# A change to a kernel

A Trainium2 kernel in raw Bass. Each change is traced through the code before it is run; then its result is given, and at the end why.

## The inputs

From the reference program:

~~~python
D_MODEL = 1024
BATCH = 1
SEQ = 1024
DEPTH = 2
D_MIX = D_MODEL
EPS = 1e-5
ATTN_HEADS = 4
ATTN_QK_DIM = 64
ATTN_V_DIM = 2 * ATTN_QK_DIM
ATTN_WIDTH = ATTN_HEADS * ATTN_V_DIM
Q_BLOCK = 128
ROPE_THETA = 500000.0
ROT_DIM = ATTN_QK_DIM // 4
SC_WIDTH = 256
SC_CONV = 3
SSD_HEADS = 4
SSD_HEAD_DIM = 64
SSD_WIDTH = SSD_HEADS * SSD_HEAD_DIM
SSD_GROUPS = 2
SSD_STATE = 128
SSD_HEADS_PER_GROUP = SSD_HEADS // SSD_GROUPS
SSD_CONV = 3
SSD_CHUNK = 128
SSD_XBC = SSD_WIDTH + 2 * SSD_GROUPS * SSD_STATE
D_FF = 2816
FFN_CONV = 3
Q_COLS = ATTN_HEADS * 2 * ATTN_QK_DIM
K_COLS = Q_COLS
V_COLS = ATTN_WIDTH
_SEG = [Q_COLS, K_COLS, V_COLS, SC_WIDTH, SC_WIDTH, SC_WIDTH, SSD_WIDTH, SSD_XBC, SSD_HEADS, SSD_HEADS]
SPLITS = [int(v) for v in np.cumsum(_SEG)[:-1]]
IN_COLS = int(sum(_SEG))
kernel_name = "hymba_style_bidir_diffattn_shortconv_ssd"
F32 = jnp.float32
~~~

The reference program's inputs, by name, type and shape:

~~~text
x: float32 [1, 1024, 1024]
positions: int32 [1, 1024]
norm_mix_g: float32 [2, 1024]
w_in: float32 [2, 1024, 3336]
lam_q1: float32 [2, 64]
lam_k1: float32 [2, 64]
lam_q2: float32 [2, 64]
lam_k2: float32 [2, 64]
subln_g: float32 [2, 128]
sc_conv_w: float32 [2, 3, 256]
ssd_conv_w: float32 [2, 3, 768]
ssd_conv_b: float32 [2, 768]
ssd_dt_bias: float32 [2, 2, 4]
ssd_a_log: float32 [2, 2, 4]
ssd_d: float32 [2, 4]
ssd_norm_g: float32 [2, 256]
w_out: float32 [2, 1024, 1024]
norm_ffn_g: float32 [2, 1024]
w_up: float32 [2, 1024, 5632]
ffn_conv_w: float32 [2, 3, 5632]
ffn_conv_b: float32 [2, 5632]
w_down: float32 [2, 2816, 1024]
final_norm_g: float32 [1024]
~~~

## The kernel

This version passes the check below. Parts that the changes do not touch are left out, as marked.

~~~python
import math
from contextlib import ExitStack
import numpy as np
import concourse.bass as bass
from concourse import mybir
F32 = mybir.dt.float32
F32R = mybir.dt.float32r
I32 = mybir.dt.int32
ALU = mybir.AluOpType
ACT = mybir.ActivationFunctionType
AX_X = mybir.AxisListType.X
P = 128
HALF = 512
EPS = 1e-5
ROPE_THETA = 500000.0
RING = 6
RAW = 3
# ... lines 18 to 21 left out
def build(nc, x, positions, norm_mix_g, w_in, lam_q1, lam_k1, lam_q2, lam_k2, subln_g, sc_conv_w,
          ssd_conv_w, ssd_conv_b, ssd_dt_bias, ssd_a_log, ssd_d, ssd_norm_g, w_out,
          norm_ffn_g, w_up, ffn_conv_w, ffn_conv_b, w_down, final_norm_g, out):
    _, S, D = x.shape
    L = w_in.shape[0]
    KT = D // P
    TB = S // P
    DQK = lam_q1.shape[1]
    DV = subln_g.shape[1]
    HEADS = 4
    ROT = DQK // 4
    R2 = ROT // 2
    HC = 2 * HEADS
    SCW = sc_conv_w.shape[2]
    SCT = SCW // P
    SSDW = ssd_norm_g.shape[1]
    XT = SSDW // P
    XBCT = ssd_conv_w.shape[2] // P
    NH = ssd_d.shape[1]
    FF = w_down.shape[1]
    FT = FF // P
    CH = 2
    NCH = FT // CH
    assert (S, D, DQK, DV, KT, TB, SCT, XT, XBCT, NH) == (1024, 1024, 64, 128, 8, 8, 2, 2, 6, 4)
    assert FT % CH == 0
    COL_Q, COL_K, COL_V, COL_SC = 0, HC * DQK, 2 * HC * DQK, 2 * HC * DQK + HEADS * DV
    COL_Z = COL_SC + 3 * SCW
    COL_XBC = COL_Z + SSDW
    COL_DT = COL_XBC + XBCT * P
# ... lines 51 to 56 stand in the diff
    DT_PANELS = (0, 1, 3, 4)
    F0_PANELS = (2, 5)
    P_F = 4
    P_G = P_F + 2 * len(F_TILES)
    P_OUT = P_G + KT * len(GROUPS)
    P_UP0 = P_OUT + 2 * KT
# ... lines 63 to 66 left out
    PANELS = P_DN + DNN
# ... lines 68 to 72 left out
    C_XW = C_G2 + KT
    C_XB = C_XW + 3 * XBCT
    C_SW = C_XB + XBCT
    C_NG = C_SW + 3 * SCT
    C_SUB = C_NG + XT
# ... lines 78 to 80 left out
    C_D = C_DTB + 2 * NH
# ... lines 82 to 84 left out
    LAM_INIT = [0.8 - 0.6 * math.exp(-0.3 * l) for l in range(L)]
    with ExitStack() as ctx:
        def sb(name, shape, dt=F32):
            return ctx.enter_context(nc.sbuf_tensor(name, shape, dt))
# ... lines 89 to 94 left out
        whi = [sb(f"whi{i}", [P, HALF], F32R) for i in range(RING)]
        wlo = [sb(f"wlo{i}", [P, HALF], F32R) for i in range(RING)]
        ident = sb("ident", [P, P])
        identr = sb("identr", [P, P], F32R)
        ones = sb("ones", [P, P])
        upto = sb("upto", [P, P])
        downto = sb("downto", [P, P])
        capf = sb("capf", [P, P])
        capb = sb("capb", [P, P])
        prm = sb("prm", [P, L, NPRM])
# ... lines 105 to 111 stand in the diff
        nmax = sb("nmax", [P, 2, 2])
# ... lines 113 to 119 stand in the diff
            def at(name, offset, shape, dt=F32):
                n = 4
# ... lines 122 to 126 left out
        h_at = region(base_h, 2 * KT * S * 4)
        a_at = region(base_a, 74 * KB)
        slab_a = sb("slab_a", [P, base_a - nc.sbuf_base + 74 * KB], mybir.dt.uint8)
        ahi = h_at("ahi", 0, [P, KT, S], F32R)
# ... lines 131 to 137 stand in the diff
        yc = a_at("yc", 48 * KB, [P, SCT, S])
# ... lines 139 to 148 stand in the diff
        seg = a_at("seg", 40 * KB, [P, 2, NH, P])
        erow = a_at("erow", 44 * KB, [P, 2, NH, P])
        xb_tok = [a_at(f"xb_tok{i}", (64 + 2 * i) * KB, [P, 4 * P]) for i in range(2)]
# ... lines 152 to 158 stand in the diff
        sqs = a_at("sqs", 40 * KB, [P, XT, S])
        acc = a_at("acc", 64 * KB, [P, S])
# ... lines 161 to 179 left out
        ps = ctx.enter_context(nc.psum_tensor("ps", [P, 8, HALF], F32))
        def pair(u):
            k = u % 4
            return ps[:, 2 * k:2 * k + 2, :].rearrange("p b n -> p (b n)")
        def pair(k):
            return ps[:, 2 * k:2 * k + 2, :].rearrange("p b n -> p (b n)")
        def half(k, h):
            return ps[:, 2 * k + h, :]
        class Count:
            def __init__(self, name, n, credit=0):
                self.sem, self.n, self.credit = ctx.enter_context(nc.semaphore(name)), n, credit
            def until(self, l, k):
                return l * self.n + k + self.credit
        s_raw = [sem(f"raw_loaded{i}") for i in range(RAW)]
        s_split = Count("panels_split", PANELS, RAW)
        s_hi = Count("panels_hi", PANELS)
        s_panel = Count("panels_used", PANELS, RING)
# ... lines 197 to 199 left out
        s_const = sem("constants_made")
# ... lines 201 to 263 left out
        s_g = Count("group_bank_ready", (TB - 1) * len(GROUPS))
        s_ge = Count("group_rows_stored", TB * len(GROUPS))
# ... lines 266 to 268 left out
        s_kl = Count("k_lo_ready", TB)
        s_kt = Count("k_transposed", TB)
        s_ks = Count("k_stack_ready", TB)
        ITS = HEADS * TB
        s_qh = Count("q_hi_split", ITS)
        s_ql = Count("q_lo_split", ITS)
        s_qt = Count("q_transposed", ITS, 2)
        s_qs = Count("q_stack_ready", ITS, 1)
        s_s = Count("scores_ready", 2 * ITS, 4)
        s_mx = Count("maxima_ready", 2 * ITS)
        s_e = Count("exps_ready", 2 * ITS, 2)
        s_rl = Count("sum_reciprocals_ready", ITS)
        s_cc = Count("mix_factor_ready", ITS)
        s_w = Count("weights_mixed", ITS, 2)
        s_wt = Count("weights_transposed", ITS, 2)
        s_we = Count("weights_key_major", ITS, 1)
# ... lines 285 to 293 stand in the diff
        s_res = Count("residual_added", KT)
        s_mr = Count("mlp_tile_scaled", 2 * FT)
# ... lines 296 to 300 left out
        s_mh = Count("mlp_hi_ready", FT)
        s_ml = Count("mlp_lo_ready", FT)
# ... lines 303 to 311 stand in the diff
                    period(hd, j + LAST)
            for j in range(TB):
                period(HEADS - 1, j + LAST)
        def exists(hd, j):
            return not isinstance(hd, int) or 0 <= hd * TB + j < ITS
        def hi_of(act, l, p, i=None, width=HALF):
            at = p if i is None else p + i * STEP
            loads = p // RAW + 1 if i is None else p // RAW + 1 + i * (STEP // RAW)
            act.wait_ge(s_raw[p % RAW], (l * (PANELS // RAW) + loads) * 16)
            act.wait_ge(s_panel.sem, s_panel.until(l, at - RING + 1))
            nc.scalar.activation(whi[p % RING][:, 0:width], raw[p % RAW][:, 0:width], ACT.Copy).then_inc(s_hi.sem, 1)
# ... lines 323 to 347 left out
        def _(sp):
# ... lines 349 to 375 left out
            w_out_t = w_out.rearrange("l (k p) n -> l p k n", p=P)
            w_up_t = w_up.rearrange("l (k p) n -> l p k n", p=P)
            def load(l, dst, src, p, i=None, also=False):
                sp.wait_ge(s_split.sem, s_split.until(l, (p if i is None else p + i * STEP) - RAW + 1 + also))
                sp.dma_start(dst, src).then_inc(s_raw[p % RAW], 16)
            def one(ap, l):
                return ap[bass.ds(l, 1)].rearrange("l p k n -> (l p) k n")
            def dt_slot(p):
                return raw[p % RAW][:, 0:16].rearrange("p (k n) -> p k n", n=8)
            def tiles_slot(p):
                return raw[p % RAW][:, :].rearrange("p (k c) -> p k c", c=P)
# ... lines 387 to 389 left out
            def load_dn(l, q, p, chunk, i=None):
                src = w_down[bass.ds(l, 1), bass.ds(chunk * (CH * P) + (q % CH) * P, P),
                             (q // CH) * HALF:(q // CH + 1) * HALF].rearrange("l p n -> (l p) n")
                load(l, raw[p % RAW][:, :], src, p, i)
            with nc.sync.Fori(0, L) as l:
# ... lines 395 to 407 left out
                for n, (_, col) in enumerate(GROUPS):
                    for k in range(KT):
                        p = P_G + KT * n + k
                        dst = raw[p % RAW][:, :].rearrange("p (k n) -> p k n", k=1)
                        src = one(w_in_t[:, :, k:k + 1, col:col + HALF], l)
                        if col == k == 0:
                            sp.dma_start(dst, src).then_inc(s_raw[p % RAW], 16)
                            continue
                        load(l, dst, src, p, also=GROUPS[(n + 1) % len(GROUPS)][1] == 0 and k == KT - 1)
# ... lines 417 to 423 stand in the diff
                    for q in range(UPN):
                        load_up(l, q, P_BODY + q, i + 1, i)
# ... lines 426 to 429 left out
            for p in range(LOOKAHEAD):
                sp.wait_ge(s_split.sem, s_split.until(L, p - RAW + 1))
                src = (w_in_t[0, :, 0:2, COL_DT:COL_DT + 8] if p in DT_PANELS else
                       w_in_t[0, :, 0:4, COL_XBC:COL_XBC + P])
                sp.dma_start((dt_slot if p in DT_PANELS else tiles_slot)(p), src).then_inc(s_raw[p % RAW], 16)
            sp.dma_start(fg_row[:, :], final_norm_g.partition_broadcast(P)).then_inc(s_fg, 16)
            for b in range(TB):
                sp.wait_ge(s_row, b + 1)
                sp.dma_start(out[0, b * P:(b + 1) * P, :], o_row[b % 2][:, :]).then_inc(s_out[b % 2], 16)
            for i in range(2):
                sp.wait_ge(s_out[i], 16 * (TB // 2))
        N_SETUP = 16 * (L * (4 + 7 + 4 + 2 + NH) + 1)
        @block.gpsimd
        def _(pool):
            g = nc.gpsimd
            g.memset(ident[:, :], 0.0).then_inc(s_const, 1)
            g.memset(ones[:, :], 1.0).then_inc(s_const, 1)
# ... lines 447 to 453 stand in the diff
                                         (capf, capf, -1e30, 1), (capb, capb, -1e30, -1)):
                g.affine_select(out=dst[:, :], in_=src[:, :], compare_op=ALU.is_ge, fill=fill, base=0,
                                pattern=[[sign, P]], channel_multiplier=-sign).then_inc(s_const, 1)
            def power(c_in, c_out, l, k, n, dst=None):
                pool.wait_ge(c_in.sem, c_in.until(l, k))
                g.tensor_tensor((rstd if dst is None else dst)[:, 0:n], small[:, 0:n], minus_half[:, 0:n],
                                ALU.pow).then_inc(c_out.sem, 1)
            def rotary(l, n, rows, b):
                v = rows[:, b, :].rearrange("p (h d) -> p h d", d=DQK)
                t1, t2 = v[:, :, 0:R2], v[:, :, R2:ROT]
                c = cosT[:, b:b + 1, :].broadcast_to([P, HC, R2])
                s = sinT[:, b:b + 1, :].broadcast_to([P, HC, R2])
                if n or b:
                    pool.wait_ge(s_rb.sem, s_rb.until(l, TB * n + b))
                pool.wait_ge(s_ge.sem, s_ge.until(l, TB * (n + 1) + b + 1))
                g.tensor_tensor(rot[:, 0, :, :], t1, c, ALU.mult)
                g.tensor_tensor(rot[:, 1, :, :], t2, s, ALU.mult)
                g.tensor_tensor(rot[:, 2, :, :], t2, c, ALU.mult)
                g.tensor_tensor(rot[:, 3, :, :], t1, s, ALU.mult).then_inc(s_ra.sem, 1)
                pool.wait_ge(s_ra.sem, s_ra.until(l, TB * n + b + 1))
                g.tensor_tensor(t1, rot[:, 0, :, :], rot[:, 1, :, :], ALU.subtract)
                g.tensor_tensor(t2, rot[:, 2, :, :], rot[:, 3, :, :], ALU.add).then_inc(s_rb.sem, 1)
            pool.wait_ge(s_aset, 3)
            with nc.gpsimd.Fori(0, L) as l:
                power(s_ms, s_rs, l, 1, TB, rs)
                for t in range(SCT):
# ... lines 480 to 482 left out
                    g.tensor_tensor(yc[:, t, :], yc[:, t, :], row, ALU.mult).then_inc(s_ss.sem, 1)
                    pool.wait_ge(s_ss.sem, s_ss.until(l, 3 * t + 1))
                    g.tensor_tensor(yc[:, t, :], yc[:, t, :], row, ALU.mult).then_inc(s_ss.sem, 1)
# ... lines 486 to 504 stand in the diff
        def _(act):
            a = nc.scalar
# ... lines 507 to 510 left out
            def operand_hi(k, gain):
                a.activation(ahi[:, k, :], xT[:, k, :], ACT.Copy, scale=gain).then_inc(s_hh.sem, 1)
            def store_rs_row(l, n, k):
                act.wait_ge(s_nb.sem, s_nb.until(l, n + 1))
                a.activation(rs_row[:, :], pair(k), ACT.Copy).then_inc(s_nr.sem, 1)
            def col(c):
                return pc[:, c:c + 1]
# ... lines 518 to 523 left out
            for l in range(L):
                a_log = prm[:, l, C_A:C_A + 2 * NH]
                last = a.activation(a_log, a_log, ACT.Exp)
# ... lines 527 to 539 left out
            with nc.scalar.Fori(0, L) as l:
# ... lines 541 to 596 left out
                for c in range(TB):
# ... lines 598 to 608 left out
                    for n in slot_tiles(c):
                        kind, t, _ = F_TILES[n]
                        if kind == "c":
                            act.wait_ge(s_panel.sem, s_panel.until(l, P_F + 2 * n + 2))
                            act.wait_ge(s_nr2.sem, s_nr2.until(l, 1))
                            a.activation(yc[:, t, :], pair(f_pair(n)), ACT.Copy).then_inc(s_sa.sem, 1)
                for n, (kind, _) in enumerate(GROUPS):
                    for k in range(KT):
                        ahead(hi_of, act, l, P_G + KT * n + k)
# ... lines 618 to 634 stand in the diff
                        act.wait_ge(s_rb.sem, s_rb.until(l, TB + b + 1))
                        if b >= 2:
                            act.wait_ge(s_kt.sem, s_kt.until(l, b - 1))
                        a.activation(ksp[b % 2][:, :, 0, :], k_tok[:, b, :].rearrange("p (h d) -> p h d", d=DQK),
# ... lines 639 to 650 stand in the diff
                    act.wait_ge(s_rl.sem, s_rl.until(l, it + 1))
                    r0 = rlsum[:, j % 4, 0:1]
# ... lines 653 to 659 stand in the diff
                    for c in range(2):
                        act.wait_ge(s_mx.sem, s_mx.until(l, 2 * it + c + 1))
                        a.activation(E[:, j % 2, c, :], pair(c), ACT.Exp, bias=nmax[:, j % 2, c:c + 1],
                                     accum_out=lsum[:, j % 2, c:c + 1]).then_inc(s_e.sem, 1)
                def store_weights(hd, j):
                    it = hd * TB + j
                    act.wait_ge(s_wt.sem, s_wt.until(l, it + 1))
# ... lines 667 to 672 stand in the diff
                    if exists(hd, p - 3):
                        head_output(hd, p - 3)
                    if exists(hd, p + 1):
# ... lines 676 to 691 stand in the diff
                    if n < KT - 1:
                        act.wait_ge(s_res.sem, s_res.until(l, n + 1))
                        square_tile(l, KT + n)
                act.wait_ge(s_panel.sem, s_panel.until(l, P_UP0))
                for k in range(KT):
# ... lines 697 to 699 left out
                    operand_hi(k, col(C_G2 + k))
# ... lines 701 to 749 left out
        def _(dve):
            v = nc.vector
            links = [0]
            def link(ins, value=None):
                links[0] += 1
                ins.then_inc(s_dlink, 1)
                dve.wait_ge(s_dlink, links[0])
            def col(c):
                return pc[:, c:c + 1]
            def add_squares(l, k):
                src = (sq, sq2)[k % 2]
# ... lines 761 to 770 left out
            def diagonals(l, n, c_rs, c_dg, dst, count, factor=rstd):
                dve.wait_ge(c_rs.sem, c_rs.until(l, n + 1))
                for b in range(count):
                    last = v.tensor_scalar(dst(b), ident[:, :], factor[:, b:b + 1], None, ALU.mult)
# ... lines 775 to 780 left out
            def operand_lo(l, k, gain):
                dve.wait_ge(s_hh.sem, s_hh.until(l, k + 1))
                n = k % KT
                v.scalar_tensor_tensor(out=alo[:, n, :], in0=xT[:, n, :], scalar=gain, in1=ahi[:, n, :].bitcast(F32),
                                       op0=ALU.mult, op1=ALU.subtract).then_inc(s_hl.sem, 1)
            def scale_tile(k, c_out):
                v.tensor_tensor(pair(k), pair(k), rs_row[:, :], ALU.mult).then_inc(c_out.sem, 1)
            def taps(l, dst, src, w0, w2, c_mid, c_end, k):
                v.scalar_tensor_tensor(out=dst[:, 1:S], in0=src[:, 0:S - 1], scalar=w0, in1=dst[:, 1:S],
                                       op0=ALU.mult, op1=ALU.add).then_inc(c_mid.sem, 1)
                dve.wait_ge(c_mid.sem, c_mid.until(l, k))
                v.scalar_tensor_tensor(out=dst[:, 0:S - 1], in0=src[:, 1:S], scalar=w2, in1=dst[:, 0:S - 1],
                                       op0=ALU.mult, op1=ALU.add).then_inc(c_end.sem, 1)
# ... lines 794 to 800 stand in the diff
            v.tensor_tensor(lamp[:, :, :, :], lamv[:, 0:4:2, :, :], lamv[:, 1:4:2, :, :], ALU.mult).then_inc(s_dlink, 1)
            links[0] += 1
            dve.wait_ge(s_dlink, links[0])
            v.tensor_reduce(lams[:, :, :], lamp[:, :, :, :], AX_X, ALU.add).then_inc(s_dset, 1)
            dve.wait_ge(s_pset, 2 * 3 + 1)
            for l in range(L):
                at = 0
                for i, n in enumerate((4 * FT, 4 * FT, C_LAM - C_G1)):
# ... lines 809 to 815 stand in the diff
            for l in range(L):
                a_row = prm[:, l, C_A:C_A + 2 * NH]
                link(v.tensor_scalar(a_row, a_row, -1.0, None, ALU.mult))
            dve.wait_ge(s_aset, 2)
            for l in range(L):
                m = prm[:, l, C_LAM:C_LAM + 1]
                link(v.tensor_tensor(m, lams[:, 1, l:l + 1], lams[:, 0, l:l + 1], ALU.subtract))
                link(v.tensor_scalar(m, m, -LAM_INIT[l], None, ALU.add))
# ... lines 824 to 840 left out
            with nc.vector.Fori(0, L) as l:
# ... lines 842 to 967 left out
                for c in range(TB):
# ... lines 969 to 978 left out
                    for g in range(XT):
                        cT = xbc[:, 4 + g:5 + g, c * P:(c + 1) * P].unsqueeze(1).broadcast_to([P, 2, 2, P])
                        e4 = erow[:, :, 2 * g:2 * g + 2, :]
                        last = v.tensor_tensor(e4, e4, cT, ALU.mult)
# ... lines 983 to 988 left out
                    for h in range(NH):
                        last = v.tensor_scalar(seg[:, 0, h, :], seg[:, 0, h, :], DT[:, c, h:h + 1], None, ALU.mult)
                    last.then_inc(s_mf.sem, 1)
                    dve.wait_ge(s_mf.sem, s_mf.until(l, c + 1))
                    for h in range(NH):
                        last = v.scalar_tensor_tensor(out=seg[:, 0, h, :], in0=seg[:, 1, h, :],
# ... lines 995 to 999 left out
                    for g in range(XT):
                        gram = ps[:, 2, g * P:(g + 1) * P].unsqueeze(1).broadcast_to([P, 2, P])
                        m = seg[:, 0, 2 * g:2 * g + 2, :]
                        last = v.tensor_tensor(m, gram, m, ALU.mult)
# ... lines 1004 to 1009 left out
                for p in range(P_G, P_OUT):
                    ahead(lo_of, dve, l, p)
                    if p == P_G + KT:
                        dve.wait_ge(s_ysum.sem, s_ysum.until(l, 1))
                        v.tensor_scalar(small[:, 0:XT * TB], ps[:, 7, 0:XT * TB], 1.0 / P, EPS, ALU.mult,
                                        ALU.add).then_inc(s_yms.sem, 1)
                        diagonals(l, 0, s_yrs, s_ydg, lambda b: sqs[:, b // TB, (b % TB) * P:(b % TB + 1) * P], XT * TB)
                    if p == P_G + 2 * KT:
                        for g in range(XT):
# ... lines 1019 to 1025 stand in the diff
                                    ALU.subtract).then_inc(s_kl.sem, 1)
                def q_hi(hd, j):
                    it = hd * TB + j
                    dve.wait_ge(s_qt.sem, s_qt.until(l, it - 1))
# ... lines 1030 to 1035 stand in the diff
                        v.tensor_reduce(nmax[:, j % 2, c:c + 1], pair(c), AX_X, ALU.max,
                                        negate=True).then_inc(s_mx.sem, 1)
                def mix_weights(hd, j):
                    it = hd * TB + j
                    dve.wait_ge(s_e.sem, s_e.until(l, 2 * it + 2))
                    dve.wait_ge(s_os.sem, s_os.until(l, it - 3))
                    v.reciprocal(rlsum[:, j % 4, :], lsum[:, j % 2, :]).then_inc(s_rl.sem, 1)
                    dve.wait_ge(s_rl.sem, s_rl.until(l, it + 1))
                    v.scalar_tensor_tensor(out=mix[:, j % 2:j % 2 + 1], in0=lsum[:, j % 2, 0:1],
                                           scalar=rlsum[:, j % 4, 1:2], in1=col(C_LAM), op0=ALU.mult,
                                           op1=ALU.mult).then_inc(s_cc.sem, 1)
                    dve.wait_ge(s_cc.sem, s_cc.until(l, it + 1))
                    dve.wait_ge(s_wt.sem, s_wt.until(l, it - 1))
# ... lines 1049 to 1054 stand in the diff
                    if exists(hd, p + 1):
# ... lines 1056 to 1079 stand in the diff
                    dve.wait_ge(s_panel.sem, s_panel.until(l, P_OUT + 2 * n + 2))
                    v.tensor_tensor(xT[:, n, :], pair(n % 4), xT[:, n, :], ALU.add).then_inc(s_res.sem, 1)
                    if n:
                        add_squares(l, KT + n - 1)
                for k in range(KT):
                    if k == 2:
                        add_squares(l, 2 * KT - 1)
                    operand_lo(l, KT + k, col(C_G2 + k))
# ... lines 1088 to 1155 left out
        def _(pe):
            t = nc.tensor
            def k_tile(outs, w_hi, w_lo, xhi, xlo, first, last):
                for h in range(2):
                    t.matmul(outs[h], w_hi, xhi[:, h * HALF:(h + 1) * HALF], start=first, stop=False)
                for h in range(2):
                    t.matmul(outs[h], w_hi, xlo[:, h * HALF:(h + 1) * HALF], start=False, stop=False)
                for h in range(2):
                    mm = t.matmul(outs[h], w_lo, xhi[:, h * HALF:(h + 1) * HALF], start=False, stop=last)
                return mm
            def halves(k, rows=P):
                return [ps[0:rows, 2 * k + h, :] for h in range(2)]
# ... lines 1168 to 1178 left out
            def feature_tile(l, p, k, i=None, ready=None, between=()):
                for kt in range(KT):
                    if ready is not None:
                        pe.wait_ge(ready[0].sem, ready[0].until(l, ready[1] + kt + 1))
                    for at, work in between:
                        if at == kt:
                            work()
                    k_tile_of(l, p, k, kt, i)
# ... lines 1187 to 1192 left out
            def rs_broadcast(l, n):
                pe.wait_ge(s_dg.sem, s_dg.until(l, n + 1))
                for b in range(TB):
                    mm = t.matmul(pair((3, 1)[n])[:, b * P:(b + 1) * P], ones[:, :], sq[:, b * P:(b + 1) * P],
                                  start=True, stop=True)
                mm.then_inc(s_nb.sem, 1)
            pe.sem_inc(s_panel.sem, s_panel.credit)
            pe.sem_inc(s_qt.sem, s_qt.credit)
# ... lines 1201 to 1207 stand in the diff
                    t.transpose(ps[:, 3 * l + i, 0:n], stage[l][i][0:n, :], ident[0:n, 0:n]).then_inc(s_pset, 1)
            pe.wait_ge(s_dlink, 2)
            t.transpose(ps[:, 6, 0:TB], pos_f[:, :], ident[0:TB, 0:TB]).then_inc(s_pset, 1)
# ... lines 1211 to 1218 left out
            with nc.tensor.Fori(0, L) as l:
# ... lines 1220 to 1243 left out
                def mixed(first, last):
                    for u in range(first, last):
                        n, kt = MIXED + u // KT, u % KT
# ... lines 1247 to 1364 left out
                for n in range(len(GROUPS)):
                    for k in range(KT):
# ... lines 1367 to 1370 left out
                        for b in range(TB):
# ... lines 1372 to 1377 left out
                            if n and k == 0:
                                pe.wait_ge(s_ge.sem, s_ge.until(l, TB * (n - 1) + b + 1))
# ... lines 1380 to 1385 left out
                            xh, xl = ahi[:, k, b * P:(b + 1) * P], alo[:, k, b * P:(b + 1) * P]
                            w_h, w_l = whi[p % RING][:, :], wlo[p % RING][:, :]
                            t.matmul(ps[:, b, :], xh, w_h, start=k == 0, stop=False)
                            t.matmul(ps[:, b, :], xh, w_l, start=False, stop=False)
                            mm = t.matmul(ps[:, b, :], xl, w_h, start=False, stop=k == KT - 1)
# ... lines 1391 to 1410 stand in the diff
                        mm = t.transpose(ps[:, 6, n * P:(n + 1) * P].bitcast(F32R),
# ... lines 1412 to 1419 stand in the diff
                        for part in range(2):
                            for h in range(2):
                                mm = t.matmul(half(c, h), qT[j % 2][:, c, part, :],
                                              kst[:, bass.ds(hd * 2 + (j // TB * 2 + c), 1), h * HALF:(h + 1) * HALF]
                                              .rearrange("p a n -> p (a n)"), start=part == 0, stop=part == 1)
                        mm.then_inc(s_s.sem, 1)
                def turn_weights(hd, j):
                    it = hd * TB + j
                    pe.wait_ge(s_w.sem, s_w.until(l, it + 1))
                    pe.wait_ge(s_we.sem, s_we.until(l, it))
# ... lines 1430 to 1432 left out
                def weigh_v(hd, j):
                    it = hd * TB + j
# ... lines 1435 to 1441 left out
                def pe_period(hd, p):
                    if exists(hd, p + 1):
                        scores(hd, p + 1)
                    if exists(hd, p - 1):
                        turn_weights(hd, p - 1)
                    if exists(hd, p - 2):
# ... lines 1448 to 1464 stand in the diff
                    for n in range(4):
                        m = 4 * h + n
# ... lines 1467 to 1523 left out
~~~

## The check

Each version is built for the chip and then run in the instruction-level simulator with its race detector on. The run must end, and the outputs must be finite and agree with the reference within bounds. A version can fail by a data race, a semaphore race, a deadlock, NaN or inf, wrong values, a read of memory that it has not written, or a refusal by the build. The simulator fills memory that was never written with NaN and refuses most reads of bytes that still belong to an earlier tile.

## Change 1, to the kernel above

~~~diff
--- before.py
+++ after.py
@@ -51,6 +51,7 @@
     F_TILES = ([("xbc", t, COL_XBC + t * P) for t in range(XBCT)] + [("z", t, COL_Z + t * P) for t in range(XT)]
                + [(kind, t, COL_SC + n * SCW + t * P) for t in range(SCT) for kind, n in (("c", 1), ("h", 2), ("b", 0))])
     GROUPS = [("v", COL_V), ("q", COL_Q), ("k", COL_K)]
+    OUT_ORDER = (6, 7, 4, 5, 0, 1, 2, 3)
     MIXED = XBCT + XT
     SLOTS = [10, 6, 6, 6, 5, 5, 5, 5]
     assert len(SLOTS) == TB and sum(SLOTS) == (len(F_TILES) - MIXED) * KT
@@ -105,7 +106,7 @@
         pc = sb("pc", [P, NPRM])
         cosT = sb("cosT", [P, TB, R2])
         sinT = sb("sinT", [P, TB, R2])
-        small = sb("small", [P, 64])
+        small = sb("small", [P, 32])
         minus_half = sb("minus_half", [P, 32])
         rstd = sb("rstd", [P, 32])
         rs = sb("rs", [P, 2 * TB])
@@ -113,7 +114,10 @@
         lsum = sb("lsum", [P, 2, 2])
         rlsum = sb("rlsum", [P, 4, 2])
         mix = sb("mix", [P, 2])
-        ssq = sb("ssq", [P, HEADS * TB])
+        ssq = sb("ssq", [P, 4])
+        eps_dv = sb("eps_dv", [P, 1])
+        sse = sb("sse", [P, 4])
+        srs = sb("srs", [P, 4])
         base_a = (nc.sbuf_base + 63) // 64 * 64
         KB = 1024
         def region(base, limit):
@@ -131,7 +135,8 @@
         alo = h_at("alo", 32 * KB, [P, KT, S], F32R)
         kst = h_at("kst", 32 * KB, [P, HC, S], F32R)
         E = h_at("E", 0, [P, 2, 2, S])
-        WT = [h_at(f"WT{i}", (20 + 4 * i) * KB, [P, TB, P]) for i in range(2)]
+        qsp = [h_at(f"qsp{i}", (16 + 2 * i) * KB, [P, 2, 2, 2, DQK], F32R) for i in range(2)]
+        qT = [h_at(f"qT{i}", (20 + 2 * i) * KB, [P, 2, 2, P], F32R) for i in range(2)]
         q_tok = a_at("q_tok", 0, [P, TB, HEADS * DV])
         v_tok = a_at("v_tok", 16 * KB, [P, TB, HEADS * DV])
         o_tok = q_tok
@@ -139,10 +144,8 @@
         ys = a_at("ys", 56 * KB, [P, XT, S])
         ksp = [a_at(f"ksp{i}", (64 + 4 * i) * KB, [P, HC, 2, DQK], F32R) for i in range(2)]
         k_tok = a_at("k_tok", 32 * KB, [P, TB, HC * DQK])
-        qsp = [a_at(f"qsp{i}", (32 + 2 * i) * KB, [P, 2, 2, 2, DQK], F32R) for i in range(2)]
-        qT = [a_at(f"qT{i}", (36 + 2 * i) * KB, [P, 2, 2, P], F32R) for i in range(2)]
         W = [a_at(f"W{i}", (40 + 4 * i) * KB, [P, S]) for i in range(2)]
-        yn = h_at("yn", 0, [P, HEADS, TB, P])
+        WT = [a_at(f"WT{i}", (64 + 4 * i) * KB, [P, TB, P]) for i in range(2)]
         xbc = a_at("xbc", 0, [P, XBCT, S])
         st = a_at("st", 24 * KB, [P, TB, XT, 2, P])
         cv = [a_at(f"cv{i}", (40 + 4 * i) * KB, [P, S]) for i in range(2)]
@@ -152,7 +155,7 @@
         xw = [a_at(f"xw{i}", (68 + 2 * i) * KB, [P, 2, NH, DQK]) for i in range(2)]
         dtT = a_at("dtT", 24 * KB, [8, S])
         rot = a_at("rot", 72 * KB, [P, 4, HC, R2])
-        osq = a_at("osq", 64 * KB, [P, P])
+        osq = a_at("osq", 72 * KB, [P, P])
         DW = TB * 2 * NH
         dtb_ = [a_at(f"dt{i}", 72 * KB + i * 4 * DW, [P, TB, 2 * NH]) for i in range(8)]
         DT_EXP, DT, DT_W, DT_DEC, DT_A, DT_CUM = (dtb_[i] for i in (2, 7, 0, 1, 4, 5))
@@ -285,9 +288,9 @@
         s_o = Count("head_product_ready", ITS, 2)
         s_oe = Count("head_output_stored", ITS, 1)
         s_os = Count("head_squares_summed", ITS, 4)
-        s_oms = Count("head_mean_squares_ready", 1)
-        s_ors = Count("head_rstd_ready", 1)
-        s_on = Count("heads_normed", HEADS)
+        s_hms = Count("head_block_eps_added", ITS)
+        s_hrs = Count("head_block_rstd_ready", ITS)
+        s_hn = Count("head_block_normed", ITS)
         s_ot = Count("heads_transposed", HEADS)
         s_yh = Count("outputs_hi_ready", KT)
         s_yl = Count("outputs_lo_ready", KT)
@@ -303,9 +306,10 @@
         s_dr = Count("down_tile_ready", NCH * (KT - 2))
         s_dn = Count("down_tile_added", NCH * KT, KT)
         STEP = UPN + DNN
+        EARLY = 3
         FIRST, LAST = -4, 3
         def pipeline(engine, period):
-            for p in range(FIRST, LAST):
+            for p in range(FIRST + EARLY, LAST):
                 period(0, p)
             with engine.Fori(0, HEADS - 1) as hd:
                 for j in range(TB):
@@ -417,7 +421,11 @@
                 for n in range(KT):
                     for h in range(2):
                         p = P_OUT + 2 * n + h
-                        load(l, tiles_slot(p), one(w_out_t[:, :, 4 * h:4 * h + 4, n * P:(n + 1) * P], l), p)
+                        src = one(w_out_t[:, :, 4 - 4 * h:8 - 4 * h, n * P:(n + 1) * P], l)
+                        if n == 0 and h == 1:
+                            sp.dma_start(tiles_slot(p), src).then_inc(s_raw[p % RAW], 16)
+                            continue
+                        load(l, tiles_slot(p), src, p, also=n == h == 0)
                 for q in range(UPN):
                     load_up(l, q, P_UP0 + q, 0)
                 with nc.sync.Fori(0, NCH - 1) as i:
@@ -447,7 +455,8 @@
             g.memset(capf[:, :], 0.0).then_inc(s_const, 1)
             g.memset(capb[:, :], 0.0).then_inc(s_const, 1)
             g.memset(minus_half[:, :], -0.5).then_inc(s_const, 1)
-            pool.wait_ge(s_const, 5)
+            g.memset(eps_dv[:, :], EPS * DV).then_inc(s_const, 1)
+            pool.wait_ge(s_const, 6)
             g.affine_select(out=ident[:, :], in_=ident[:, :], compare_op=ALU.not_equal, fill=1.0, base=0,
                             pattern=[[-1, P]], channel_multiplier=1).then_inc(s_const, 1)
             for dst, src, fill, sign in ((upto, ones, 0.0, 1), (downto, ones, 0.0, -1),
@@ -486,19 +495,30 @@
                     pool.wait_ge(s_sc.sem, s_sc.until(l, 5 * t + 4))
                     g.tensor_tensor(yc[:, t, :], yc[:, t, :], row, ALU.mult).then_inc(s_ss.sem, 1)
                 power(s_yms, s_yrs, l, 1, XT * TB)
-                for n, rows in enumerate((q_tok, k_tok)):
-                    for b in range(TB):
-                        rotary(l, n, rows, b)
                 def q_lo(hd, j):
                     src = q_tok[:, j % TB, bass.ds(hd * DV + j // TB * DV, DV)].rearrange("p (c d) -> p c d", d=DQK)
                     pool.wait_ge(s_qh.sem, s_qh.until(l, hd * TB + j + 1))
                     g.tensor_tensor(qsp[j % 2][:, :, 1, :, :], src.unsqueeze(2).broadcast_to([P, 2, 2, DQK]),
                                     qsp[j % 2][:, :, 0, :, :].bitcast(F32), ALU.subtract).then_inc(s_ql.sem, 1)
+                def head_power(hd, j):
+                    it, c = hd * TB + j, j % 4
+                    pool.wait_ge(s_os.sem, s_os.until(l, it + 1))
+                    g.tensor_tensor(sse[:, c:c + 1], ssq[:, c:c + 1], eps_dv[:, :], ALU.add).then_inc(s_hms.sem, 1)
+                    pool.wait_ge(s_hms.sem, s_hms.until(l, it + 1))
+                    g.tensor_tensor(srs[:, c:c + 1], sse[:, c:c + 1], minus_half[:, 0:1],
+                                    ALU.pow).then_inc(s_hrs.sem, 1)
+                for b in range(TB):
+                    rotary(l, 0, q_tok, b)
+                for b in range(TB):
+                    rotary(l, 1, k_tok, b)
+                    if b >= 5:
+                        q_lo(0, b - 5)
                 def pool_period(hd, p):
                     if exists(hd, p + 4):
                         q_lo(hd, p + 4)
+                    if exists(hd, p - 3):
+                        head_power(hd, p - 3)
                 pipeline(nc.gpsimd, pool_period)
-                power(s_oms, s_ors, l, 1, ITS)
                 power(s_ms, s_rs, l, 2, TB, rs)
             power(s_ms, s_rs, L, 1, TB, rs)
         @block.scalar
@@ -618,17 +638,23 @@
                         if n == k == 0:
                             act.wait_ge(s_yz.sem, s_yz.until(l, TB))
                             a.activation(sqs[:, :, :], ys[:, :, :], ACT.Square).then_inc(s_ysq.sem, 1)
-                    for b in range(TB):
+                    for b in range(TB if kind != "k" else 0):
                         if b < TB - 1:
                             act.wait_ge(s_g.sem, s_g.until(l, (TB - 1) * n + b + 1))
                         else:
                             act.wait_ge(s_panel.sem, s_panel.until(l, P_G + KT * (n + 1)))
-                        dst = {"v": v_tok, "q": q_tok, "k": k_tok}[kind]
+                        dst = {"v": v_tok, "q": q_tok}[kind]
                         r = rs[:, TB + b:TB + b + 1] if kind == "q" else rs[:, b:b + 1]
                         a.activation(dst[:, b, :], ps[:, b, :], ACT.Copy, scale=r).then_inc(s_ge.sem, 1)
+                def q_stack(hd, j):
+                    it = hd * TB + j
+                    act.wait_ge(s_qt.sem, s_qt.until(l, it + 1))
+                    act.wait_ge(s_s.sem, s_s.until(l, 2 * it - 2))
+                    a.activation(qT[j % 2][:, :, :, :].rearrange("p c s q -> p (c s q)"), ps[:, 6, :],
+                                 ACT.Copy).then_inc(s_qs.sem, 1)
                 def store_stack(b):
                     act.wait_ge(s_kt.sem, s_kt.until(l, b + 1))
-                    a.activation(kst[:, :, b * P:(b + 1) * P], pair(b % 4).rearrange("p (h n) -> p h n", n=P),
+                    a.activation(kst[:, :, b * P:(b + 1) * P], pair(b % 3).rearrange("p (h n) -> p h n", n=P),
                                  ACT.Copy).then_inc(s_ks.sem, 1)
                 for b in range(TB + 1):
                     if b < TB:
@@ -639,12 +665,8 @@
                                      ACT.Copy).then_inc(s_kh.sem, 1)
                     if b:
                         store_stack(b - 1)
-                def q_stack(hd, j):
-                    it = hd * TB + j
-                    act.wait_ge(s_qt.sem, s_qt.until(l, it + 1))
-                    act.wait_ge(s_s.sem, s_s.until(l, 2 * it - 2))
-                    a.activation(qT[j % 2][:, :, :, :].rearrange("p c s q -> p (c s q)"), ps[:, 6, :],
-                                 ACT.Copy).then_inc(s_qs.sem, 1)
+                    if b == 6:
+                        q_stack(0, 0)
                 def head_output(hd, j):
                     it = hd * TB + j
                     act.wait_ge(s_o.sem, s_o.until(l, it + 1))
@@ -653,7 +675,7 @@
                     a.activation(o_tok[:, j % TB, bass.ds(hd * DV + j // TB * DV, DV)], ps[:, 7, 0:DV], ACT.Copy,
                                  scale=r0).then_inc(s_oe.sem, 1)
                     a.activation(osq[:, :], ps[:, 7, 0:DV], ACT.Square, scale=r0,
-                                 accum_out=ssq[:, bass.ds(it, 1)]).then_inc(s_os.sem, 1)
+                                 accum_out=ssq[:, j % 4:j % 4 + 1]).then_inc(s_os.sem, 1)
                 def exps(hd, j):
                     it = hd * TB + j
                     act.wait_ge(s_w.sem, s_w.until(l, it - 1))
@@ -667,6 +689,13 @@
                     act.wait_ge(s_o.sem, s_o.until(l, it - 1))
                     a.activation(WT[j % 2][:, :, :].rearrange("p b q -> p (b q)"), pair(2),
                                  ACT.Copy).then_inc(s_we.sem, 1)
+                y_parts = (yc[:, 0, :], yc[:, 1, :], ys[:, 0, :], ys[:, 1, :])
+                def part_hi(kt):
+                    a.activation(ahi[:, kt, :], y_parts[kt - HEADS], ACT.Copy).then_inc(s_yh.sem, 1)
+                def head_hi(h):
+                    act.wait_ge(s_ot.sem, s_ot.until(l, h + 1))
+                    act.wait_ge(s_w.sem, s_w.until(l, ITS - 1 + h // 2))
+                    a.activation(ahi[:, h, :], pair(h), ACT.Identity, bias=0.0, scale=col(C_SUB)).then_inc(s_yh.sem, 1)
                 def act_period(hd, p):
                     if exists(hd, p + 2):
                         q_stack(hd, p + 2)
@@ -676,16 +705,23 @@
                         exps(hd, p + 1)
                     if exists(hd, p - 1):
                         store_weights(hd, p - 1)
+                    left = ITS + 3 - (hd * TB + p) if isinstance(hd, int) else None
+                    if left == 6:
+                        part_hi(6)
+                    if left == 5:
+                        part_hi(7)
+                    if left == 4:
+                        act.wait_ge(s_s.sem, s_s.until(l, 2 * ITS))
+                        part_hi(4)
+                        part_hi(5)
+                    if left == 3:
+                        head_hi(0)
+                    if left == 2:
+                        head_hi(1)
+                        head_hi(2)
+                    if left == 1:
+                        head_hi(3)
                 pipeline(nc.scalar, act_period)
-                for t, src in enumerate((yc[:, 0, :], yc[:, 1, :], ys[:, 0, :], ys[:, 1, :])):
-                    if t == 0:
-                        act.wait_ge(s_on.sem, s_on.until(l, 1))
-                    a.activation(ahi[:, HEADS + t, :], src, ACT.Copy).then_inc(s_yh.sem, 1)
-                for h in range(HEADS):
-                    act.wait_ge(s_ot.sem, s_ot.until(l, h + 1))
-                    if h == 0:
-                        act.wait_ge(s_ot.sem, s_ot.until(l, HEADS))
-                    a.activation(ahi[:, h, :], pair(h), ACT.Identity, bias=0.0, scale=col(C_SUB)).then_inc(s_yh.sem, 1)
                 for n in range(KT):
                     ahead(hi_of, act, l, P_OUT + 2 * n)
                     ahead(hi_of, act, l, P_OUT + 2 * n + 1)
@@ -794,7 +830,7 @@
             dve.sem_inc(s_split.sem, s_split.credit)
             dve.sem_inc(s_w.sem, s_w.credit)
             dve.sem_inc(s_dn.sem, s_dn.credit)
-            dve.wait_ge(s_const, 10)
+            dve.wait_ge(s_const, 11)
             link(v.tensor_copy(identr[:, :], ident[:, :]))
             dve.wait_ge(s_setup, N_SETUP)
             link(v.tensor_copy(pos_f[:, :], pos_i[:, :]))
@@ -809,7 +845,7 @@
                     link(v.tensor_copy(prm[:, l, at:at + n], ps[:, 3 * l + i, 0:n]))
                     at += n
                 sub = prm[:, l, C_SUB:C_SUB + 1]
-                link(v.tensor_scalar(sub, sub, 1.0 - LAM_INIT[l], None, ALU.mult))
+                link(v.tensor_scalar(sub, sub, (1.0 - LAM_INIT[l]) * DV ** 0.5, None, ALU.mult))
             for l in range(L):
                 link(v.tensor_copy(prm[:, l, C_GN:C_GN + KT], prm[:, (l + 1) % L, C_G1:C_G1 + KT]))
             dve.wait_ge(s_aset, 1)
@@ -1019,7 +1055,13 @@
                             dve.wait_ge(s_ynb.sem, s_ynb.until(l, g + 1))
                             v.scalar_tensor_tensor(out=ys[:, g, :], in0=ys[:, g, :], scalar=col(C_NG + g),
                                                    in1=pair(2 + g), op0=ALU.mult, op1=ALU.mult).then_inc(s_yn.sem, 1)
-                for b in range(TB):
+                def store_k(b):
+                    if b < TB - 1:
+                        dve.wait_ge(s_g.sem, s_g.until(l, (TB - 1) * 2 + b + 1))
+                    else:
+                        dve.wait_ge(s_panel.sem, s_panel.until(l, P_OUT))
+                    v.tensor_scalar(k_tok[:, b, :], ps[:, b, :], rs[:, b:b + 1], None, ALU.mult).then_inc(s_ge.sem, 1)
+                def k_lo(b):
                     dve.wait_ge(s_kh.sem, s_kh.until(l, b + 1))
                     rows = k_tok[:, b, :].rearrange("p (h d) -> p h d", d=DQK)
                     v.tensor_tensor(ksp[b % 2][:, :, 1, :], rows, ksp[b % 2][:, :, 0, :].bitcast(F32),
@@ -1030,6 +1072,16 @@
                     src = q_tok[:, j % TB, bass.ds(hd * DV + j // TB * DV, DV)].rearrange("p (c d) -> p c d", d=DQK)
                     v.tensor_copy(qsp[j % 2][:, :, 0, :, :], src.unsqueeze(2).broadcast_to([P, 2, 2, DQK])
                                   ).then_inc(s_qh.sem, 1)
+                for b in range(3):
+                    store_k(b)
+                for b in range(3, TB):
+                    store_k(b)
+                    k_lo(b - 3)
+                q_hi(0, 0)
+                q_hi(0, 1)
+                for b in range(TB - 3, TB):
+                    k_lo(b)
+                q_hi(0, 2)
                 def maxima(hd, j):
                     for c in range(2):
                         dve.wait_ge(s_s.sem, s_s.until(l, 2 * (hd * TB + j) + c + 1))
@@ -1049,6 +1101,21 @@
                     v.scalar_tensor_tensor(out=W[j % 2][:, :], in0=E[:, j % 2, 1, :],
                                            scalar=mix[:, j % 2:j % 2 + 1], in1=E[:, j % 2, 0, :],
                                            op0=ALU.mult, op1=ALU.add).then_inc(s_w.sem, 1)
+                y_parts = (yc[:, 0, :], yc[:, 1, :], ys[:, 0, :], ys[:, 1, :])
+                def head_scale(hd, j):
+                    dve.wait_ge(s_hrs.sem, s_hrs.until(l, hd * TB + j + 1))
+                    o = o_tok[:, j % TB, bass.ds(hd * DV + j // TB * DV, DV)]
+                    v.tensor_scalar(o, o, srs[:, j % 4:j % 4 + 1], None, ALU.mult).then_inc(s_hn.sem, 1)
+                def part_lo(n):
+                    kt = OUT_ORDER[n]
+                    dve.wait_ge(s_yh.sem, s_yh.until(l, n + 1))
+                    v.tensor_tensor(alo[:, kt, :], y_parts[kt - HEADS], ahi[:, kt, :].bitcast(F32),
+                                    ALU.subtract).then_inc(s_yl.sem, 1)
+                def head_lo(h):
+                    dve.wait_ge(s_yh.sem, s_yh.until(l, HEADS + h + 1))
+                    v.scalar_tensor_tensor(out=alo[:, h, :], in0=pair(h), scalar=col(C_SUB),
+                                           in1=ahi[:, h, :].bitcast(F32), op0=ALU.mult,
+                                           op1=ALU.subtract).then_inc(s_yl.sem, 1)
                 def dve_period(hd, p):
                     if exists(hd, p + 4):
                         q_hi(hd, p + 4)
@@ -1056,24 +1123,22 @@
                         maxima(hd, p + 1)
                     if exists(hd, p):
                         mix_weights(hd, p)
+                    if exists(hd, p - 3):
+                        head_scale(hd, p - 3)
+                    left = ITS + 3 - (hd * TB + p) if isinstance(hd, int) else None
+                    if left == 4:
+                        part_lo(0)
+                        part_lo(1)
+                        part_lo(2)
+                        part_lo(3)
+                    if left == 3:
+                        head_lo(0)
+                    if left == 2:
+                        head_lo(1)
+                        head_lo(2)
+                    if left == 1:
+                        head_lo(3)
                 pipeline(nc.vector, dve_period)
-                dve.wait_ge(s_os.sem, s_os.until(l, ITS))
-                v.tensor_scalar(small[:, 0:ITS], ssq[:, :], 1.0 / DV, EPS, ALU.mult, ALU.add).then_inc(s_oms.sem, 1)
-                dve.wait_ge(s_ors.sem, s_ors.until(l, 1))
-                for h in range(HEADS):
-                    for b in range(TB):
-                        last = v.tensor_scalar(yn[:, h, b, :], o_tok[:, b, h * DV:(h + 1) * DV],
-                                               rstd[:, h * TB + b:h * TB + b + 1], None, ALU.mult)
-                    last.then_inc(s_on.sem, 1)
-                for t, src in enumerate((yc[:, 0, :], yc[:, 1, :], ys[:, 0, :], ys[:, 1, :])):
-                    dve.wait_ge(s_yh.sem, s_yh.until(l, t + 1))
-                    v.tensor_tensor(alo[:, HEADS + t, :], src, ahi[:, HEADS + t, :].bitcast(F32),
-                                    ALU.subtract).then_inc(s_yl.sem, 1)
-                for h in range(HEADS):
-                    dve.wait_ge(s_yh.sem, s_yh.until(l, HEADS + h + 1))
-                    v.scalar_tensor_tensor(out=alo[:, h, :], in0=pair(h), scalar=col(C_SUB),
-                                           in1=ahi[:, h, :].bitcast(F32), op0=ALU.mult,
-                                           op1=ALU.subtract).then_inc(s_yl.sem, 1)
                 for n in range(KT):
                     ahead(lo_of, dve, l, P_OUT + 2 * n)
                     ahead(lo_of, dve, l, P_OUT + 2 * n + 1)
@@ -1201,7 +1266,7 @@
             pe.sem_inc(s_s.sem, s_s.credit)
             pe.sem_inc(s_wt.sem, s_wt.credit)
             pe.sem_inc(s_o.sem, s_o.credit)
-            pe.wait_ge(s_const, 10)
+            pe.wait_ge(s_const, 11)
             pe.wait_ge(s_setup, N_SETUP)
             for l in range(L):
                 for i, n in enumerate((4 * FT, 4 * FT, C_LAM - C_G1)):
@@ -1391,20 +1456,10 @@
                             if k == KT - 1 and b < TB - 1:
                                 mm.then_inc(s_g.sem, 1)
                         mm.then_inc(s_panel.sem, 1)
-                for b in range(TB):
-                    pe.wait_ge(s_kl.sem, s_kl.until(l, b + 1))
-                    if b < 4:
-                        pe.wait_ge(s_ge.sem, s_ge.until(l, TB * 2 + 2 * b + 2))
-                    else:
-                        pe.wait_ge(s_ks.sem, s_ks.until(l, b - 3))
-                    for h in range(HC):
-                        mm = t.transpose(pair(b % 4)[:, h * P:(h + 1) * P].bitcast(F32R),
-                                         ksp[b % 2][:, h, :, :].rearrange("p a d -> p (a d)"), identr[:, :])
-                    mm.then_inc(s_kt.sem, 1)
                 def q_turn(hd, j):
                     it = hd * TB + j
                     if isinstance(hd, int) and it == 0:
-                        pe.wait_ge(s_ks.sem, s_ks.until(l, TB))
+                        pe.wait_ge(s_ge.sem, s_ge.until(l, TB * 2 + 7))
                     pe.wait_ge(s_ql.sem, s_ql.until(l, it + 1))
                     pe.wait_ge(s_qs.sem, s_qs.until(l, it))
                     for n in range(4):
@@ -1412,8 +1467,23 @@
                                          qsp[j % 2][:, n // 2, n % 2, :, :].rearrange("p a d -> p (a d)"),
                                          identr[:, :])
                     mm.then_inc(s_qt.sem, 1)
+                for b in range(TB):
+                    pe.wait_ge(s_kl.sem, s_kl.until(l, b + 1))
+                    if b < 3:
+                        pe.wait_ge(s_ge.sem, s_ge.until(l, TB * 2 + 2 * b + 2))
+                    else:
+                        pe.wait_ge(s_ks.sem, s_ks.until(l, b - 2))
+                    for h in range(HC):
+                        mm = t.transpose(pair(b % 3)[:, h * P:(h + 1) * P].bitcast(F32R),
+                                         ksp[b % 2][:, h, :, :].rearrange("p a d -> p (a d)"), identr[:, :])
+                    mm.then_inc(s_kt.sem, 1)
+                    if b == 4:
+                        q_turn(0, 0)
+                q_turn(0, 1)
                 def scores(hd, j):
                     it = hd * TB + j
+                    if isinstance(hd, int) and it == 0:
+                        pe.wait_ge(s_ks.sem, s_ks.until(l, TB))
                     pe.wait_ge(s_qs.sem, s_qs.until(l, it + 1))
                     for c in range(2):
                         pe.wait_ge(s_e.sem, s_e.until(l, 2 * it - 1 + c))
@@ -1448,17 +1518,39 @@
                         weigh_v(hd, p - 2)
                     if exists(hd, p + 3):
                         q_turn(hd, p + 3)
-                pipeline(nc.tensor, pe_period)
-                for h in range(HEADS):
-                    pe.wait_ge(s_on.sem, s_on.until(l, h + 1))
+                def turn_head(h):
+                    pe.wait_ge(s_hn.sem, s_hn.until(l, (h + 1) * TB))
+                    if h < 2:
+                        pe.wait_ge(s_e.sem, s_e.until(l, 2 * ITS - 1 + h))
+                    else:
+                        pe.wait_ge(s_we.sem, s_we.until(l, ITS))
                     for b in range(TB):
-                        mm = t.transpose(pair(h)[:, b * P:(b + 1) * P], yn[:, h, b, :], ident[:, :])
+                        mm = t.transpose(pair(h)[:, b * P:(b + 1) * P], o_tok[:, b, h * DV:(h + 1) * DV], ident[:, :])
                     mm.then_inc(s_ot.sem, 1)
-                pe.wait_ge(s_yl.sem, s_yl.until(l, KT))
+                def tail_period(hd, p):
+                    pe_period(hd, p)
+                    left = ITS + 3 - (hd * TB + p) if isinstance(hd, int) else None
+                    if left in (4, 3, 2):
+                        turn_head(4 - left)
+                pipeline(nc.tensor, tail_period)
                 for n in range(KT):
+                    if n == 0:
+                        pe.wait_ge(s_yl.sem, s_yl.until(l, HEADS + 1))
                     if n >= 4:
                         pe.wait_ge(s_res.sem, s_res.until(l, n - 3))
-                    feature_tile(l, P_OUT + 2 * n, n % 4)
+                    for m, kt in enumerate(OUT_ORDER):
+                        p = P_OUT + 2 * n + m // 4
+                        if m % 4 == 0:
+                            pe.wait_ge(s_split.sem, s_split.until(l, p + 1))
+                        if n == 0 and m == 4:
+                            turn_head(3)
+                        if n == 0:
+                            pe.wait_ge(s_yl.sem, s_yl.until(l, m + 1))
+                        j = kt % 4
+                        mm = k_tile(halves(n % 4), whi[p % RING][:, j * P:(j + 1) * P], wlo[p % RING][:, j * P:(j + 1) * P],
+                                    ahi[:, kt, :], alo[:, kt, :], m == 0, m == KT - 1)
+                        if m % 4 == 3:
+                            mm.then_inc(s_panel.sem, 1)
                 def down_half(chunk, h, p, i=None):
                     for q in range(CH):
                         pe.wait_ge(s_split.sem, s_split.until(l, p + q + 1 if i is None else p + q + 1 + i * STEP))
~~~

### Trace

1. Hunks in order.
- `OUT_ORDER` is new. `small` shrinks to 32, `ssq` to 4 columns; `eps_dv`, `sse`, `srs` are new.
- `qsp` and `qT` move to the h region (16-20 and 20-24 KB), `WT` to the a region (64-72 KB), `osq` to 72 KB; `yn` goes.
- `s_hms`, `s_hrs`, `s_hn` replace `s_oms`, `s_ors`, `s_on`. `pipeline` starts at p = -1.
- w_out panels load rows 4-7 first, with one merged wait. `s_const` goes to 6 and 11.
- Pool: `head_power` per block, three early `q_lo`.
- ACT: no k stores, `pair(b % 3)`, an early `q_stack`, operand work in the tail.
- DVE: `store_k`, early `q_hi`, `head_scale`, `part_lo`, `head_lo`; C_SUB is scaled.
- PE: early `q_turn`, `turn_head`, reordered output product.

2. Does the later pipeline start skip or repeat an item? The old p=-4,-3,-2 held `q_hi`/`q_lo` 0,1,2, `q_turn` 0,1 and `q_stack` 0. Exactly these are now written out. p=-1 continues with q_hi(3), q_turn(2), q_stack(1), scores(0).

3. `s_ge` now has two incrementing engines. Could DVE's k increments mix with ACT's q increments? PE at n=2, k=0 waits `s_ge.until(l, TB * (n - 1) + b + 1)`, up to 16, for every b. `s_g` for k comes only at k=KT-1. All 16 ACT increments therefore precede `store_k(0)`. The `rs` read is ordered through the same chain.

4. Early q buffers. `qsp` covers ahi[4], `qT` covers ahi[5]. `q_hi(0,0)` follows `store_k(7)`, which waits `s_panel` at P_OUT, so all group matmuls have read ahi. The rotated q rows are ready because k_lo(4) waits s_kh=5, and ACT waited s_rb=TB+5.

5. Can the start deadlock? Pool reaches q_lo(0,0) after rotary k5. It needs q_hi(0,0), behind k_lo(4), which needs s_kh=5, s_rb=13 and s_kt=3; PE b=2 needs s_kl=3 and s_ge=22, which is store_k(5), issued before k_lo(2). Pool then does k6, q_lo(0,1) (q_hi(0,1) follows at once), k7, and q_lo(0,2), whose q_hi(0,2) follows k_lo(7) and needs s_qt=1. PE's q_turn(0,0), after b=4, needs q_lo(0,0) only. q_turn(0,1) needs s_qs for q_stack(0,0), at ACT b=6 after kt=6, and PE b=5 precedes it. No cycle.

6. PSUM for k: b=0,1,2 write banks 0-1, 2-3, 4-5 after s_ge=18, 20, 22, so those banks were stored. b=3 waits s_ks=1, b=7 waits s_ks=5, which is stack 4 on pair 1. q_turn(0,0) writes bank 6 after s_ge=23, i.e. store_k(6). Scores wait s_ks=TB before overwriting banks 0-3, and bank 5 is free by then too.

7. Moved a-region tiles. `WT` overlays `ksp`; its last reader is PE's b=7 transpose, before the turn of weights that ACT waits for. `osq` overlays `rot` (1 KB); ACT's kh(7) waited for the last rotary. `W` over k_tok is ordered after k_lo(7) on DVE.

8. Four-column rings. Could head_output(it) overwrite ssq[it%4] before Pool reads it-4? weigh_v(it) follows turn_weights(it+1) on PE, which waits mix_weights(it+1). On DVE that follows head_scale(it-3), which waited s_hrs=it-2, after Pool read it-4. The same chain protects `srs`, as head_power(it) waits s_os=it+1. `sse` to `srs` is separated by the `s_hms` wait.

9. Values. (ssq + EPS*DV)^-0.5 times DV^0.5 equals (ssq/DV + EPS)^-0.5; the factor sits in C_SUB. The six memsets plus five selects give 11. `small` columns printed reach 16; uses in omitted lines are not decided here.

10. Tail numbers: left = 35-g. At PE g=31, turn_head(0) waits s_hn=8 and s_e item 63, so exps(31,0) has released banks 0-1. g=32: s_e 64 releases banks 2-3. g=33: s_we=32 releases banks 4-5. turn_head(3) waits s_hn=32, behind head_output(31), which releases bank 7; bank 6 was emptied by q_stack(31).

11. Tail SBUF. part_hi(6), part_hi(7) write 24-32 KB, unused by E, qsp or qT. part_hi(4), part_hi(5) wait s_s=64, after q_turn(31) and scores(31). head_hi(0), head_hi(1) overwrite E slot 0 after s_w=31, which is mix(30), an even item; head_hi(2), head_hi(3) overwrite slot 1 after s_w=32. part_lo overwrites kst[4..7] after mix_weights(31), which waited s_e=64, so scores are finished.

12. Could the tail stop? ACT g=33 does head_output(30), then head_hi(1), head_hi(2). The second needs turn_head(2), behind weigh_v(31). Its omitted waits cannot be counted, but head_output(30) and store_weights(31) are already issued ahead. head_hi(3) needs turn_head(3), which needs s_yl up to 5 and s_hn=32. DVE gives head_lo(0) at g=32, head_lo(1), head_lo(2) at g=33, and head_scale(31) before head_lo(3) at g=34. That order resolves.

13. Output product. s_yh runs 6,7,4,5,0,1,2,3, and part_lo indexes `OUT_ORDER[n]` with s_yh=n+1. Panel h=0 holds rows 4-7, and j=kt%4 gives 2,3,0,1; panel h=1 holds rows 0-3. Is pair(0) overwritten with head 0 still in it? The first matmul waits s_yl=HEADS+1=5, which includes head_lo(0), itself behind head_hi(0). Between m=3 and m=4 turn_head(3) writes banks 6-7. The Trainium skill's PSUM page puts `first_mm` clearing at one bank, so banks 0-1 keep their partial sum. Later tiles come after s_yl=8.

14. Load wait. With `also`, panel P_OUT waits for s_split P_OUT-1; panel P_OUT+1 needs P_OUT+1-3+1, the same count. The unguarded DMA is covered.

15. No fault stands. The riskiest access is the output product starting in banks 0-1 over head 0's transpose; `s_yl.until(l, HEADS + 1)` closes it. Remaining doubt lies in omitted lines. The forecast is that the version will pass.

Verdict before the run: it passes the check (chance of passing: 85 in 100).

### Result

The version passed the check.

## Why change 1 passed

A near version deadlocked:

~~~text
DeadlockException: Deadlock detected!
simulate(): machine quiescent with 7 timeline(s) still parked — deadlock:
  Core 0: DVE waits for ACT, ACT waits for PL, PL waits for DVE.
  The program has branches, so an instruction said to be still to come may never run.
  Core 0: DVE is stuck at I-4703 (TensorTensor, kernel.py:1064): k_hi_ready (Sem176) is 4 and must be >= 5. ACT I-2417 (Activation, kernel.py:661) adds 1 on each pass of its loop, and ACT is stuck in that loop at I-2441; 7 more instructions would add to it.
[cut]
~~~

From that version to this one (the hunks that bear on the fault; 5 others are left out):

~~~diff
--- before.py
+++ after.py
@@ -496,24 +501,22 @@
                     g.tensor_tensor(qsp[j % 2][:, :, 1, :, :], src.unsqueeze(2).broadcast_to([P, 2, 2, DQK]),
                                     qsp[j % 2][:, :, 0, :, :].bitcast(F32), ALU.subtract).then_inc(s_ql.sem, 1)
-                def head_norm(hd, j):
-                    it = hd * TB + j
-                    o = o_tok[:, j % TB, bass.ds(hd * DV + j // TB * DV, DV)]
+                def head_power(hd, j):
+                    it, c = hd * TB + j, j % 4
                     pool.wait_ge(s_os.sem, s_os.until(l, it + 1))
-                    g.tensor_tensor(srs[:, 0:1], ssq[:, bass.ds(it, 1)], eps_dv[:, :], ALU.add).then_inc(s_hms.sem, 1)
+                    g.tensor_tensor(sse[:, c:c + 1], ssq[:, c:c + 1], eps_dv[:, :], ALU.add).then_inc(s_hms.sem, 1)
                     pool.wait_ge(s_hms.sem, s_hms.until(l, it + 1))
-                    g.tensor_tensor(srs[:, 1:2], srs[:, 0:1], minus_half[:, 0:1], ALU.pow).then_inc(s_hrs.sem, 1)
-                    pool.wait_ge(s_hrs.sem, s_hrs.until(l, it + 1))
-                    g.tensor_tensor(o, o, srs[:, 1:2].broadcast_to([P, DV]), ALU.mult).then_inc(s_hn.sem, 1)
+                    g.tensor_tensor(srs[:, c:c + 1], sse[:, c:c + 1], minus_half[:, 0:1],
+                                    ALU.pow).then_inc(s_hrs.sem, 1)
                 for b in range(TB):
                     rotary(l, 0, q_tok, b)
                 for b in range(TB):
                     rotary(l, 1, k_tok, b)
-                    if b in (3, 5, 7):
-                        q_lo(0, b // 2 - 1)
+                    if b >= 5:
+                        q_lo(0, b - 5)
                 def pool_period(hd, p):
                     if exists(hd, p + 4):
                         q_lo(hd, p + 4)
                     if exists(hd, p - 3):
-                        head_norm(hd, p - 3)
+                        head_power(hd, p - 3)
                 pipeline(nc.gpsimd, pool_period)
                 power(s_ms, s_rs, l, 2, TB, rs)
~~~

The place most easily broken is the three early `q_lo` calls inside Pool's k rotary loop. Pool is in order here, so a call placed too early withholds a rotation that its own operand depends on.

`q_lo(0, 0)` waits for `q_hi(0, 0)`. DVE issues that after `k_lo(4)`, which waits for `s_kh` = 5. ACT's fifth k activation waits `s_rb.until(l, TB + b + 1)` = 13, the rotation of k row 4.

The near version used `if b in (3, 5, 7)` with `q_lo(0, b // 2 - 1)`, so `q_lo(0, 0)` came after row 3 and ahead of row 4. Pool waited for DVE, DVE for ACT, ACT for Pool. The message shows that ring, with `k_hi_ready` at 4 where 5 is needed.

`if b >= 5` with `q_lo(0, b - 5)` puts the first call after row 5, so row 4 is already rotated. `q_lo(0, 1)` follows row 6 and needs only the next DVE copy. `q_lo(0, 2)` follows row 7, which `k_lo(7)` ahead of `q_hi(0, 2)` needs. The deciding rule, from the code and the message, is that no Pool wait may depend on a rotation that Pool issues later.

On a chip. No chip run of this version is shown, and a pass in the simulator leaves that open.

The trace in hindsight. The forecast was right. Step 5 decided it: it placed `q_lo(0,0)` after rotary k5 and listed `s_kh`=5, `s_rb`=13 and `s_kt`=3 behind `q_hi(0,0)`, the same ring that the near version closed.

Step 5 is false in "needs q_lo(0,0) only": `q_turn(0, 0)` also waits `s_ge` = 23, from `store_k(6)`, which DVE issues before `q_hi(0, 0)`.

Step 8 is false at the last item in "weigh_v(it) follows turn_weights(it+1)": for 31 no such call exists. `turn_weights(31)` waits for `mix_weights(31)`, which `head_scale(27)` precedes.

Step 9 left uses of `small` in omitted lines open, and step 12 left omitted `weigh_v` waits open; the pass settles both for this simulated run.

To carry over. When work of a later stage is hoisted into an in-order engine's producing loop, follow its operand's wait back through the other engines and check that it needs no iteration of that loop still to be issued.
